# A change to a kernel

A Trainium2 kernel in raw Bass. Each change is traced through the code before it is run; then its result is given, and at the end why.

## The inputs

From the reference program:

~~~python
D_MODEL = 1024
BATCH = 1
SEQ = 256
DEPTH = 1
N_META = 16
MIX_WIDTH = D_MODEL
POOL_WIDTH = MIX_WIDTH // 2
POOL_WINDOWS = (2, 4, 8, 16)
N_POOL_GROUPS = 4
POOL_GROUP = POOL_WIDTH // N_POOL_GROUPS
GLA_HEADS = 4
GLA_VDIM = MIX_WIDTH - POOL_WIDTH
GLA_HEAD_V = GLA_VDIM // GLA_HEADS
GLA_KDIM = GLA_VDIM // 2
GLA_HEAD_K = GLA_KDIM // GLA_HEADS
GATE_RANK = 16
GATE_NORMALIZER = 16.0
CHUNK = 64
N_GROUPS = 4
EXPERTS_PER_GROUP = 4
N_EXPERTS = N_GROUPS * EXPERTS_PER_GROUP
TOP_K_IN_GROUP = 2
EXPERT_HIDDEN = D_MODEL // 4
EPS = 1e-6
IN_COLS = POOL_WIDTH + 2 * GLA_KDIM + 2 * GLA_VDIM + GATE_RANK
SPLIT_POINTS = (POOL_WIDTH,
                POOL_WIDTH + GLA_KDIM,
                POOL_WIDTH + 2 * GLA_KDIM,
                POOL_WIDTH + 2 * GLA_KDIM + GLA_VDIM,
                POOL_WIDTH + 2 * GLA_KDIM + 2 * GLA_VDIM)
DEPTH_2 = 2
GRID_W = 64
CTX_LEN = 256
HEAD_DIM = 64
MIX_WIDTH_2 = D_MODEL
A_HEADS = 6
A_KV = 2
A_WINDOW = 128
A_BLOCK = 128
def setup_inputs(seed=0):
    out = dict(first_inputs(seed))
    for name, value in second_inputs(seed + 1).items():
        if name != "x":
            out[name + "_2"] = value
    return out
def setup_inputs(seed=0):
    import zlib
    import numpy as np
    out = dict(_drawn_inputs(seed))
    spreads = {}
    factors = {'b_router_group': 6.407,
     'b_router_expert': 8.0,
     'b_ada_2': 2.781,
     'norm_ffn1_2': 8.0,
     'norm_mix_2': 8.0,
     'q_norm_glob_2': 8.0,
     'k_norm_glob_2': 8.0,
     'sink_win_2': 8.0,
     'rpb_nbr_2': 8.0,
     'norm_ffn2_2': 8.0,
     'norm_final_2': 2.821}
    for name, (base, spread) in spreads.items():
        noise = np.random.default_rng([zlib.crc32(name.encode()), seed]).standard_normal(out[name].shape)
        drawn = base * np.exp(spread * noise) if base else spread * noise
        out[name] = __import__('jax').numpy.asarray(drawn.astype(out[name].dtype))
    for name, factor in factors.items():
        out[name] = (out[name] * factor).astype(out[name].dtype)
    return out
~~~

## The kernel

This version passes the check below. Parts that the changes do not touch are left out, as marked.

~~~python
from contextlib import ExitStack
import numpy as np
import concourse.bass as bass
from concourse import mybir
ALU = mybir.AluOpType
ACT = mybir.ActivationFunctionType
F32 = mybir.dt.float32
F32R = mybir.dt.float32r
AX_X = mybir.AxisListType.X
P = 128
D = 1024
KD = D // P
N_META, SEQ, CTX = 16, 256, 256
# ... lines 14 to 30 left out
A_HEADS, B_HEADS, C_HEADS = 6, 4, 6
HEADS = A_HEADS + B_HEADS + C_HEADS
KA, VA, KB, VB, KC, VC = 8, 9, 10, 11, 12, 15
# ... lines 34 to 37 left out
UNIT = 16 * P
# ... lines 39 to 46 left out
def shape_constants():
# ... lines 48 to 64 left out
    inv = np.float32(10000.0) ** (-np.arange(n_freq, dtype=np.float32) / n_freq)
# ... lines 66 to 82 left out
        self.sem, self.base = sem, base
    def at(self, n):
        return self.base + n
# ... lines 86 to 88 left out
def program(nc, a, out):
    with ExitStack() as ctx:
# ... lines 91 to 93 left out
        def signal(role, total):
            if role not in counted:
                counted[role] = [sem(role), 0]
            s, base = counted[role]
            counted[role][1] += total
            return Signal(s, base)
# ... lines 100 to 128 left out
        root_one = sb("root_one", [P, 1])
        ident, ones_d = base[:, 0:128], base[:, 128:256]
        one, eps, rank = base[:, 256:257], base[:, 257:258], base[:, 258:262]
# ... lines 132 to 155 left out
                    ("prob", [P, 3, 4], F32), ("combT", [16, T1], F32), ("lgT", [20, T1], F32),
                    ("comb_hi", [16, T1], F32R), ("comb_lo", [16, T1], F32R), ("pick", [16, 16], F32R)])
        R3 = carve([("hf_hi", [P, FFN_F, T2], F32R), ("hf_lo", [P, FFN_F, T2], F32R)])
        R4 = carve([("proj2", [P, PROJ2, T2], F32), ("k_sw", [P, 2, T2], F32), ("vt", [P, 5, 4, P], F32),
                    ("s", [P, 3, 2, T2], F32), ("pT", [P, 2, 2, T2], F32), ("bias_rev", [P, 2, C_HEADS * SEQ], F32),
                    ("att", [P, 1408], F32), ("sink", [P, A_HEADS], F32), ("neg_sink", [P, A_HEADS], F32),
                    ("st", [P, 3, 4, 4], F32)])
        RO = carve([("o_rows", [P, 2, D], F32)])
        x_rows, meta_rows, ctx_rows, vec_rows, bada_rows = R0.values()
        (proj1, glr_raw, glr_hi, glr_lo, glr, wgu, win_a, win_b, cnt, poolw, lga, lgb, qz, kt, kend, v_tok, k_tok,
         sT, S) = R1.values()
        oT = RG["oT"]
        hm_hi, hm_lo, comb = R2.values()
        wr, wr_hi, wr_lo, rb, lg, r4a, r4b, r4c, oh_g, r1a, r1b, r1c, pg, r16, oh1, prob, combT, lgT, comb_hi, comb_lo, pick = RR.values()
        hf_hi, hf_lo = R3.values()
        proj2, k_sw, vt, s, pT, bias_rev, att, sink, neg_sink, st = R4.values()
# ... lines 172 to 177 left out
        def streamed(name, units, groups, elems):
            u0 = sum(x["units"] for x in stream)
            g0 = sum(x["groups"] for x in stream)
            d = dict(name=name, units=units, groups=groups, elems=elems, u0=u0, g0=g0)
            stream.append(d)
            return d
        st_in1 = streamed("in1", 8, 8, UNIT)
        st_out1 = streamed("out1", 4, 4, UNIT)
        st_moe_a = streamed("moe_a", MOE_F, MOE_F, UNIT)
        st_moe_b = streamed("moe_b", 16, 8, UNIT)
        layers = []
        for l in range(2):
            layers.append(dict(
                f1a=streamed("f1a", FFN_F, FFN_F, UNIT), f1b=streamed("f1b", 16, 8, 11 * P),
                q=streamed("q", 4, 4, UNIT), kv=streamed("kv", 5, 5, UNIT), out=streamed("out", 4, 4, UNIT),
                f2a=streamed("f2a", FFN_F, FFN_F, UNIT), f2b=streamed("f2b", 16, 8, 11 * P)))
        elems_of = [x["elems"] for x in stream for _ in range(x["units"])]
        N_UNITS = len(elems_of)
# ... lines 196 to 198 left out
        hi_done = signal("hi_done", 0)
        lo_done = signal("lo_done", 0)
        unit_done = signal("unit_done", 0)
        acc_free = signal("acc_free", 0)
        ada_full = [sem("ada_full_0"), sem("ada_full_1")]
        ada_mac = signal("ada_mac", 0)
        ada_sum = signal("ada_sum", 0)
        mod_done = signal("mod_done", 0)
        dve_chain = signal("dve_chain", 0)
        act_chain = signal("act_chain", 0)
        pool_chain = signal("pool_chain", 0)
        pe_chain = signal("pe_chain", 0)
        ld_rows, ld_x, ld_ctx = sem("ld_rows"), sem("ld_x"), sem("ld_ctx")
        ld_small = sem("ld_small")
        ld_router, ld_att, ld_bias, st_out = sem("ld_router"), sem("ld_att"), sem("ld_bias"), sem("st_out")
        N_ROWS = 1 + len(VEC) + 2 + 2
        norms = []
        for name in ("mix1", "ffn1", "end1", "l0a", "l0b", "l0c", "l1a", "l1b", "l1c", "end2"):
            norms.append(dict(name=name, sq=signal("norm_sq", 8), ms=signal("norm_ms", 8), root=signal("norm_root", 1),
                              rstd=signal("norm_rstd", 1), t=signal("norm_t", 8), w=signal("norm_w", 8),
                              hi=signal("norm_hi", 0 if "end" in name else 8),
                              lo=signal("norm_lo", 0 if "end" in name else 8)))
        norm_of = {n["name"]: n for n in norms}
        def ffn_signals(n, weighted=False):
            return dict(silu=signal("silu", n), comb=signal("weighted", n if weighted else 0), hi=signal("hidden_hi", n),
                        lo=signal("hidden_lo", n))
# ... lines 225 to 228 left out
        turned = signal("turned", 12)
        rows_out = signal("rows_out", 12)
        y_ready = [signal("y_ready", 8)]
        ev = {k: sem("ev_" + k) for k in (
            "low_zero", "low_split", "low_sum", "low_out", "win_zero", "windows", "z_sum", "z_ln", "b_sum", "exps",
            "keys", "pooled_sum", "pooled_out", "chunk_turned", "chunk_rows", "scores", "scores_out", "causal",
            "o_sum", "o_out", "chunk_state", "state", "silu_r", "o_sq", "o_ms", "o_root", "r_split", "gla_out", "gla_hi", "gated", "logits", "logits_out", "logits_turned", "g_shift", "g_exp",
            "e_shift", "e_exp", "shares", "shares_turned", "shares_out", "share_sum", "share_out", "share_out_odd")}
        def row(h, m, c0, c1):
            return h[:, m, c0:c1] if isinstance(m, int) else h[:, bass.ds(m, 1), c0:c1].rearrange("p o t -> p (o t)")
# ... lines 239 to 242 left out
        for l in range(2):
            n = len(score_units(l))
            pairs = 16 if l == 0 else 8
            attn.append(dict(
                units=score_units(l), pairs=pairs, pre_sq=signal("at_pre_sq", 3), pre_pe=signal("at_pre_pe", 15),
# ... lines 248 to 254 stand in the diff
               2: [("norm", KB), ("value", VB), ("rope", 3)], 3: [("rope", 4), ("rope", KB)], 4: [("value", VC)],
               5: [("value", VC + 1), ("value", VC + 2)]}
# ... lines 257 to 261 left out
        def taken_with(tile):
            return 0 if tile < KA else (tile - KA) // 2 + 1
        def score_banks(l, i):
            return 2 * ((layers[l]["out"]["g0"] + i) % 2)
        def queries_of(t):
            return ((0, SEQ), (SEQ, T2)) if t is None else ((0, T2),)
        def pair_done(l, i):
            u = attn[l]["units"]
            return u[i][1] != 0
        def pair_index(l, i):
            return i if attn[l]["units"][i][1] is None else (8 if l == 0 else 0) + attn[l]["units"][i][0]
        def y_cols(l, i):
            c0 = SEQ if attn[l]["units"][i][1] is None else 0
            return slice(c0, c0 + 256)
        def kind(n):
            return "A" if n < A_HEADS else "B" if n < A_HEADS + B_HEADS else "C"
        def key_tile(n):
# ... lines 279 to 282 left out
            kv = n // 3 if kind(n) == "A" else (n - A_HEADS) // 2
            which = 0 if kind(n) == "A" else 1
            if HD * kv == off:
                return proj2[off:off + HD, KA if which == 0 else KB, :]
            return k_sw[off:off + HD, which, :]
        def value_cols(n, j):
            if kind(n) == "A":
                t, kv = 0, n // 3
            elif kind(n) == "B":
                t, kv = 1, (n - A_HEADS) // 2
            else:
                m = n - A_HEADS - B_HEADS
                t, kv = 2 + m // 2, m % 2
# ... lines 296 to 312 left out
        def _(sp):
# ... lines 314 to 333 left out
            def linear(stg, w, col0=0, units=None):
                wv = w.rearrange("(k p) n -> p k n", p=P)
                for i in units or range(stg["units"]):
                    def parts(r, i=i):
                        v = r.rearrange("p (k n) -> p k n", k=KD)
                        c = col0 + 2 * P * i
                        return [(v[:, 0:4, :], wv[:, 0:4, c:c + 2 * P]), (v[:, 4:8, :], wv[:, 4:8, c:c + 2 * P])]
                    unit(stg["u0"] + i, (stg["u0"] + i) % 2, parts)
# ... lines 342 to 392 left out
            for l in range(2):
# ... lines 394 to 403 left out
                sp.dma_start(att[:, :], a["att"]).then_inc(ld_att, 16)
                sp.dma_start(sink[:, :], a["sink_win_2"][l:l + 1, :].to_broadcast([P, A_HEADS])).then_inc(ld_att, 16)
# ... lines 406 to 414 left out
                linear(L["kv"], a["w_in_2"][l], D, range(3, 5))
                linear(L["out"], a["w_out_2"][l])
# ... lines 417 to 421 left out
        def _(act):
            chain = [0]
            def link(ins):
                chain[0] += 1
                ins.then_inc(act_chain.sem, 1)
                act.wait_ge(act_chain.sem, chain[0])
            def split_hi(u, slot, elems):
                if isinstance(u, int) and u >= N_UNITS:
                    return
                act.wait_ge(raw_full[slot], 32 * (u // 2) + 32 if isinstance(u, int) else u * 16 + (32 - 16 * slot))
                need(act, unit_done, u - 1)
                nc.scalar.copy(w_hi[:, slot, 0:elems], raw[:, slot, 0:elems]).then_inc(hi_done.sem, 1)
            def next_hi(stg, i, j, per=4):
                u = stg["u0"] + per * i + j + 2
                slot = (stg["u0"] + j) % 2
                if isinstance(u, int):
                    if u < N_UNITS:
                        split_hi(u, slot, elems_of[u])
                else:
                    split_hi(u, slot, stg["elems"])
# ... lines 442 to 451 left out
            def square(nm, k, slot, h, T, first=0):
                n = norm_of[nm]
# ... lines 454 to 460 stand in the diff
                    if squares and i:
                        act.wait_ge(acc_free.sem, acc_free.at(stg["g0"] + i))
# ... lines 463 to 469 stand in the diff
            def norm(nm, after, h, T, first=0, scale=None, shift=None, dest=None, splits=((0, None),), rows_squared=KD,
                     behind=None):
# ... lines 472 to 476 left out
                nc.scalar.activation(rstd[:, 0:T], ps[:, 5, 0:T], ACT.Sqrt, bias=eps).then_inc(n["root"].sem, 1)
                for k in range(KD):
# ... lines 479 to 482 left out
                    for q, (c0, c1) in enumerate(splits):
                        ins = nc.scalar.activation(o[:, c0:c1], tmp_a[:, k % 2, c0:c1], ACT.Identity, scale=scale(k, q),
                                                   bias=shift(k, q) if shift else 0.0)
                    ins.then_inc(n["w"].sem, 1)
                    if behind:
                        act.wait_ge(n["w"].sem, n["w"].at(k + 1))
                        behind(k)
            def ffn_up(stg, sig, T, n_units, hi, l, ada):
                first, per = ADA[ada] if ada else (0, 0)
                plan = ada_plan(per)
                def step(i, j, work):
# ... lines 494 to 498 left out
                    act.wait_ge(unit_done.sem, stg["u0"] + n + 1)
# ... lines 500 to 542 left out
            nc.scalar.activation(lga[:, :, :], lga[:, :, :], ACT.Ln, bias=one).then_inc(ev["z_ln"], 1)
# ... lines 544 to 546 left out
            for t in range(2):
                for c0, n in CHUNKS:
                    ins = nc.scalar.activation(kend[:, t, c0:c0 + n], lgb[:, t, c0:c0 + n], ACT.Exp, scale=-1.0,
                                               bias=lgb[:, t, c0 + n - 1:c0 + n])
# ... lines 551 to 560 left out
            for h in range(4):
                nc.scalar.activation(proj1[:, 4 + h, :], ps[:, h, 0:T1], ACT.Sqrt, scale=float(D // P),
                                     bias=eps).then_inc(ev["o_root"], 1)
# ... lines 564 to 570 left out
            nc.scalar.activation(r4b[:, :, :], r4a[:, :, :], ACT.Exp).then_inc(ev["g_exp"], 1)
            act.wait_ge(ev["e_shift"], 1)
            nc.scalar.activation(prob[:, :, :], r4c[:, :, :], ACT.Exp).then_inc(ev["e_exp"], 1)
# ... lines 574 to 579 left out
            norm("end1", end_of(st_moe_b), h1, SEQ, first=N_META, scale=lambda k, q: vec[:, fin + k:fin + k + 1], dest=h2, splits=((0, SEQ),), rows_squared=KD - 1,
                 behind=lambda k: square("l0a", k, k % 2, h2, T2))
# ... lines 582 to 586 left out
            for l in range(2):
                L, A = layers[l], attn[l]
                last = l == 1
                TQ = SEQ if last else T2
                modulated(f"l{l}a", layers[0]["f2b"] if last else st_moe_b, l, 0, T2, KD - 1 if last else KD)
                ffn_up(L["f1a"], L["sig"][0], T2, FFN_F, hf_hi, l, "l1_f1a" if last else "f1a")
                ffn_down(L["f1b"], 0, None if last else "f1b", (f"l{l}b", h2, T2))
                modulated(f"l{l}b", L["f1b"], l, 3, T2, KD - 1)
                linear(L["q"], ada=None if last else "q")
                def pre_square(t):
                    i = NORM_TILES.index(t)
                    Tn = T2 if t == KB else TQ
                    act.wait_ge(acc_free.sem, acc_free.at(L["kv"]["g0"] + taken_with(t)))
# ... lines 600 to 602 left out
                def pre_work(i):
# ... lines 604 to 606 left out
                    for x in PRE.get(i, []):
# ... lines 608 to 611 left out
                        if what == "norm":
                            Tn = T2 if t == KB else TQ
                            ins = nc.scalar.activation(tmp_b[:, NORM_TILES.index(t) % 2, 0:Tn], ps[:, pre_bank(x), 0:Tn],
                                                       ACT.Sqrt, scale=1.0 if t == KB else float(HD), bias=eps)
                        else:
                            ins = nc.scalar.copy(vt[:, V_TILES.index(t), :, :],
                                                 ps[:, pre_bank(x), :].rearrange("p (t d) -> p t d", t=4))
# ... lines 619 to 630 stand in the diff
                    j, t = A["units"][i]
                    b, x, nq = score_banks(l, i), i % 3, len(queries_of(t))
                    act.wait_ge(A["logits"].sem, A["logits"].at(i + 1))
                    if i >= 3:
                        act.wait_ge(A["turned"].sem, A["turned"].at(i - 2))
                    for h in range(2):
                        for q, (c0, c1) in enumerate(queries_of(t)):
                            e = h * nq + q
                            ins = nc.scalar.activation(s[:, x, h, c0:c1], ps[:, b + h, c0:c1], ACT.Exp,
                                                       bias=st[:, x, 1, e:e + 1], accum_out=st[:, x, 2, e:e + 1])
                    if kind(2 * j) == "A":
                        ins = nc.scalar.activation(st[:, x, 3, 0:2 * nq], st[:, x, 3, 0:2 * nq], ACT.Exp)
                    ins.then_inc(A["exped"].sem, 1)
                def outs(i):
                    act.wait_ge(A["turned"].sem, A["turned"].at(i + 1))
                    nc.scalar.copy(pT[:, i % 2, 0, :], ps[:, 4, :]).then_inc(A["pt_first"].sem, 1)
                def yhi(i):
# ... lines 648 to 660 stand in the diff
                ffn_down(L["f2b"], 1, None if last else "f2b", ("end2", h2, SEQ) if last else ("l1a", h2, T2))
            fin = VEC["final2"][0]
            norm("end2", end_of(layers[1]["f2b"]), h2, SEQ, scale=lambda k, q: vec[:, fin + k:fin + k + 1], dest=h2, splits=((0, SEQ),),
                 rows_squared=KD - 1)
        @block.vector
        def _(dve):
            chain = [0]
            def link(ins):
                chain[0] += 1
                ins.then_inc(dve_chain.sem, 1)
                dve.wait_ge(dve_chain.sem, chain[0])
            tt, ts, stt = nc.vector.tensor_tensor, nc.vector.tensor_scalar, nc.vector.scalar_tensor_tensor
            def split_lo(u, slot, elems):
                dve.wait_ge(hi_done.sem, u + 1)
                tt(w_lo[:, slot, 0:elems], raw[:, slot, 0:elems], w_hi[:, slot, 0:elems].bitcast(F32),
                   ALU.subtract).then_inc(lo_done.sem, 1)
            def next_lo(stg, i, j, per=4):
                u = stg["u0"] + per * i + j + 2
                slot = (stg["u0"] + j) % 2
                if isinstance(u, int):
                    if u < N_UNITS:
                        split_lo(u, slot, elems_of[u])
                else:
                    split_lo(u, slot, stg["elems"])
            def ada_quarter(j, quarter):
                slot = quarter % 2
                dve.wait_ge(ada_full[slot], 32 * j + 16 * (quarter // 2) + 16)
                for kk in range(2):
                    k = 2 * quarter + kk
                    for v in range(2):
                        if k == 0:
                            if v == 0:
                                need(dve, ada_sum, j)
                            ins = ts(ada_acc[:, v, :], ada_w[:, slot, kk, :], sc_c[:, k, v:v + 1], None, ALU.mult)
                        else:
                            dve.wait_ge(ada_mac.sem, 16 * j + 2 * k + v - 1)
                            ins = stt(out=ada_acc[:, v, :], in0=ada_w[:, slot, kk, :], scalar=sc_c[:, k, v:v + 1],
                                      in1=ada_acc[:, v, :], op0=ALU.mult, op1=ALU.add)
                        ins.then_inc(ada_mac.sem, 1)
            def ada_out(j):
# ... lines 701 to 703 left out
                tt(mod[:, v, :], ps[:, 4, 0:2 * nj].rearrange("p (t v) -> p t v", v=2), b_ada[:, v, :],
                   ALU.add).then_inc(mod_done.sem, 1)
            def norm(nm, h, T, first=0, split=True):
                n = norm_of[nm]
                dve.wait_ge(n["root"].sem, n["root"].at(1))
                nc.vector.reciprocal(rstd[:, 0:T], rstd[:, 0:T]).then_inc(n["rstd"].sem, 1)
                dve.wait_ge(n["rstd"].sem, n["rstd"].at(1))
                def t_row(k):
                    if k >= 2:
                        dve.wait_ge(n["w"].sem, n["w"].at(k - 1))
                    tt(tmp_a[:, k % 2, 0:T], h[:, k, first:first + T], rstd[:, 0:T], ALU.mult).then_inc(n["t"].sem, 1)
# ... lines 715 to 721 left out
            def ffn_up(stg, sig, T, n_units, ada, weighted=False):
                first, per = ADA[ada] if ada else (0, 0)
                plan = ada_plan(per)
                def step(i, j, work):
# ... lines 726 to 732 left out
                    if weighted:
                        e = 2 * i + j // 2
                        ce = comb[:, e, :] if isinstance(e, int) else comb[:, bass.ds(e, 1), :].rearrange("p o t -> p (o t)")
                        tt(tmp_a[:, j % 2, 0:T], tmp_a[:, j % 2, 0:T], ce, ALU.mult).then_inc(sig["comb"].sem, 1)
                        dve.wait_ge(sig["comb"].sem, sig["comb"].at(n + 1))
                    need(dve, sig["lo"], n - 1)
                    tt(tmp_b[:, j % 2, 0:T], tmp_a[:, j % 2, 0:T], ps[:, 2 * (g % 2) + 1, 0:T], ALU.mult).then_inc(acc_free.sem, 1)
# ... lines 740 to 748 left out
                if ada and n_units % 4 == 0:
                    ada_out(first + per * nb - 1)
                for j in range(n_units % 4):
                    step(nb, j, False)
                    if j == 0 and ada:
                        ada_out(first + per * nb - 1)
            def ffn_down(stg, add, ada):
                first, per = ADA[ada] if ada else (0, 0)
                plan = ada_plan(per)
                def body(i):
                    for j in range(4):
# ... lines 760 to 763 left out
                        if j % 2:
                            m = 2 * i + j // 2
                            dve.wait_ge(unit_done.sem, stg["u0"] + 4 * i + j + 1)
                            add(m, ps[:, 2 * ((stg["g0"] + j // 2) % 2), :]).then_inc(acc_free.sem, 1)
# ... lines 768 to 771 left out
                if ada:
                    ada_out(first + per * 4 - 1)
            def add_plain(m, acc):
                return tt(row(h1, m, 0, T1), acc[:, 0:T1], row(h1, m, 0, T1), ALU.add)
            def add_gated(T):
                def add(m, acc):
                    for v in range(T // SEQ):
                        c0 = SEQ * v
                        g = gate[:, m, v:v + 1] if isinstance(m, int) else gate[:, bass.ds(m, 1), v:v + 1].rearrange("p o t -> p (o t)")
                        ins = stt(out=row(h2, m, c0, c0 + SEQ), in0=acc[:, c0:c0 + SEQ], scalar=g,
# ... lines 782 to 788 stand in the diff
                    work, complete = ada_of_unit(ada, i)
                    if complete is not None:
                        ada_out(complete)
                    u, g = stg["u0"] + i, stg["g0"] + i
                    dve.wait_ge(unit_done.sem, u + 1)
# ... lines 794 to 800 stand in the diff
            dve.wait_ge(turned.sem, turned.at(1))
            nc.vector.tensor_copy(vec[:, :], ps[:, 0, 0:VEC_ROWS]).then_inc(rows_out.sem, 1)
# ... lines 803 to 818 left out
            split_lo(0, 0, UNIT)
            split_lo(1, 1, UNIT)
# ... lines 821 to 825 left out
            linear(st_in1, to_proj1, "in1")
# ... lines 827 to 832 left out
            link(tt(win_b[:, :, 1:n], win_a[:, :, 1:n], win_a[:, :, 0:n - 1], ALU.add))
            link(tt(win_a[:, 1:4, 3:n], win_b[:, 1:4, 3:n], win_b[:, 1:4, 1:n - 2], ALU.add))
            link(tt(win_b[:, 2:4, 7:n], win_a[:, 2:4, 7:n], win_a[:, 2:4, 3:n - 4], ALU.add))
            link(tt(win_a[:, 3:4, 15:n], win_b[:, 3:4, 15:n], win_b[:, 3:4, 7:n - 8], ALU.add))
            for g, w in enumerate((win_b, win_a, win_b, win_a)):
                ins = tt(w[:, g, PAD:n], w[:, g, PAD:n], cnt[:, g, :], ALU.mult)
            link(ins)
            for g, w in enumerate((win_b, win_a, win_b, win_a)):
# ... lines 841 to 862 left out
            tt(kt[:, :, :], kt[:, :, :], proj1[:, 6:8, :], ALU.mult).then_inc(ev["keys"], 1)
# ... lines 864 to 872 left out
            for n, (c0, L) in enumerate(CHUNKS):
                dve.wait_ge(ev["scores"], n + 1)
# ... lines 875 to 898 left out
            stt(out=proj1[:, 12:16, :], in0=oT[:, :, :], scalar=vec[:, gw:gw + 1], in1=proj1[:, 12:16, :], op0=ALU.mult,
                op1=ALU.mult).then_inc(ev["gated"], 1)
            dve.wait_ge(ev["gated"], 1)
            for h in range(4):
                dve.wait_ge(ev["o_root"], h + 1)
                link(nc.vector.reciprocal(proj1[:, 4 + h, :], proj1[:, 4 + h, :]))
                tt(oT[:, h, :], proj1[:, 12 + h, :], proj1[:, 4 + h, :], ALU.mult).then_inc(ev["gla_out"], 1)
# ... lines 906 to 952 left out
            for t in range(3):
                ins = tt(r16[:, t, :].rearrange("p (g k) -> p g k", g=4),
                         oh_g[:, t, :].rearrange("p (g o) -> p g o", o=1).to_broadcast([P, 4, 4]),
                         r4a[:, t, :].rearrange("p (o k) -> p o k", o=1).to_broadcast([P, 4, 4]), ALU.mult)
# ... lines 957 to 971 left out
            def modulation(l, nw, m, after):
# ... lines 973 to 976 left out
                for v in range(2):
                    ins = stt(out=coef[:, :, v], in0=mod[:, t0 + 8:t0 + 16, v], scalar=1.0, in1=vec[:, w0:w0 + 8],
                              op0=ALU.add, op1=ALU.mult)
                link(ins)
            def gates(l, m, by):
                t0 = 72 * l + 8 * m + 16
                need(dve, mod_done, {0: 6, 3: 12, 6: 18}[m] + ADA_CHUNKS * l)
                link(ts(gate[:, :, :], mod[:, t0:t0 + 8, :], by, None, ALU.mult))
            for l in range(2):
                L, A = layers[l], attn[l]
                last = l == 1
                TQ = SEQ if last else T2
                modulation(l, "ffn1", 0, layers[0]["f2b"] if last else st_moe_b)
                norm(f"l{l}a", h2, T2)
                ffn_up(L["f1a"], L["sig"][0], T2, FFN_F, "l1_f1a" if last else "f1a")
                gates(l, 0, 0.5)
                ffn_down(L["f1b"], add_gated(T2), None if last else "f1b")
                modulation(l, "mix", 3, L["f1b"])
                norm(f"l{l}b", h2, T2)
                gates(l, 3, 1.0)
# ... lines 997 to 1002 stand in the diff
                        if what == "norm":
                            k = NORM_TILES.index(t)
                            Tn = T2 if t == KB else TQ
                            dve.wait_ge(A["pre_act"].sem, A["pre_act"].at(pre_count(("norm", "value"), n + 1)))
                            nc.vector.reciprocal(tmp_b[:, k % 2, 0:Tn], tmp_b[:, k % 2, 0:Tn]).then_inc(A["pre_inv"].sem, 1)
                            dve.wait_ge(A["pre_inv"].sem, A["pre_inv"].at(k + 1))
                            w0 = VEC["k_norm" if t == KB else "q_norm"][0] + l
                            stt(out=proj2[:, t, 0:Tn], in0=proj2[:, t, 0:Tn], scalar=vec[:, w0:w0 + 1],
                                in1=tmp_b[:, k % 2, 0:Tn], op0=ALU.mult, op1=ALU.mult).then_inc(A["normed"].sem, 1)
                        elif what == "rope":
                            dve.wait_ge(A["pre_pe"].sem, A["pre_pe"].at(n + 1))
                            tt(tmp_a[:, 0, 0:SEQ], proj2[:, t, 0:SEQ], cos, ALU.mult)
                            tt(tmp_a[:, 1, 0:SEQ], ps[:, pre_bank(x), 0:SEQ], sin, ALU.mult).then_inc(A["rot"].sem, 1)
                            dve.wait_ge(A["rot"].sem, A["rot"].at(pre_count(("rope",), n + 1)))
# ... lines 1017 to 1026 stand in the diff
                    top, low, shifted = st[:, x, 0, 0:2 * nq], st[:, x, 1, 0:2 * nq], st[:, x, 3, 0:2 * nq]
                    def by_head(v):
                        return v.rearrange("p (h q) -> p h q", h=2)
                    dve.wait_ge(A["scores"].sem, A["scores"].at(i + 1))
                    link(nc.vector.reduce_max(top, ps[:, b:b + 2, :].rearrange("p h (q k) -> p (h q) k", q=nq), AX_X))
                    if kind(2 * j) == "A":
                        ns, sk = [v[:, 2 * j:2 * j + 2].rearrange("p (h o) -> p h o", o=1).to_broadcast([P, 2, nq])
                                  for v in (neg_sink, sink)]
                        link(stt(out=by_head(low), in0=by_head(top), scalar=-1.0, in1=ns, op0=ALU.mult, op1=ALU.min))
                        tt(by_head(shifted), by_head(low), sk, ALU.add).then_inc(A["logits"].sem, 1)
                    else:
                        ts(low, top, -1.0, None, ALU.mult).then_inc(A["logits"].sem, 1)
                def sums(i):
                    j, t = A["units"][i]
                    x, n = i % 3, 2 * len(queries_of(t))
                    dve.wait_ge(A["exped"].sem, A["exped"].at(i + 1))
# ... lines 1043 to 1048 stand in the diff
                def ylo(i):
                    p = pair_index(l, i)
                    dve.wait_ge(A["yhi"].sem, A["yhi"].at(p + 1))
# ... lines 1052 to 1066 stand in the diff
                            m, c0 = 2 * i + t, SEQ * v
                            ins = stt(out=h2[:, m, c0:c0 + SEQ], in0=acc[:, t, c0:c0 + SEQ], scalar=gate[:, m, v:v + 1],
                                      in1=h2[:, m, c0:c0 + SEQ], op0=ALU.mult, op1=ALU.add)
                    return ins
                linear(L["out"], add_h2, None if last else "out")
                modulation(l, "ffn2", 6, L["out"])
                norm(f"l{l}c", h2, TQ)
                ffn_up(L["f2a"], L["sig"][1], TQ, FFN_F, None if last else "f2a")
                gates(l, 6, 0.5)
                ffn_down(L["f2b"], add_gated(TQ), None if last else "f2b")
# ... lines 1077 to 1081 left out
        def _(pool):
            chain = [0]
            def link(ins):
                chain[0] += 1
                ins.then_inc(pool_chain.sem, 1)
                pool.wait_ge(pool_chain.sem, chain[0])
# ... lines 1088 to 1110 left out
            for n, (c0, L) in enumerate(CHUNKS):
# ... lines 1112 to 1120 left out
            for l in range(2):
# ... lines 1122 to 1126 left out
                pool.wait_ge(ld_att, (l + 1) * 32)
                pool.wait_ge(ld_bias, (l + 1) * 16 * GRID_H * C_HEADS)
                by_head = bias_rev[:, :, :].rearrange("p q (h k) -> p (q h) k", k=SEQ)
                tt(by_head, by_head, nbr_mask.rearrange("p (o k) -> p o k", o=1).to_broadcast([P, 2 * C_HEADS, SEQ]),
                   ALU.add).then_inc(A["bias"].sem, 1)
# ... lines 1132 to 1141 stand in the diff
        @block.tensor
        def _(pe):
            mm = nc.tensor.matmul
            def turn(dst, src, n):
                return nc.tensor.transpose(dst, src, ident[0:n, 0:n])
            def products(acc, slot, cols, moving, T, first, last):
                n = len(moving)
                for i, (c, (m_hi, m_lo)) in enumerate(zip(cols, moving)):
# ... lines 1150 to 1152 left out
                    ins = mm(acc, w2, m_hi, start=False, stop=(last and i == n - 1))
# ... lines 1154 to 1180 left out
            def linear(stg, T, ready=None, squares=None, ada=None, tail=None, behind=None, i0=0):
                for i in range(i0, stg["units"]):
                    u, g = stg["u0"] + i, stg["g0"] + i
                    begin(u, g)
                    two_tiles(u, g % 2, lambda t, k: 2 * P * k + P * t, T, ready if i == 0 else None)
                    if i == 0 and tail is not None:
                        ada_sums(tail)
                    complete = ada_of_unit(ada, i)[1]
                    if complete is not None:
                        ada_sums(complete)
                    if behind:
                        behind(i)
                    if squares and i:
                        for k in (2 * i - 2, 2 * i - 1):
                            mean_square(squares, k, k % 2, T, k == 0, False)
# ... lines 1196 to 1207 left out
                    two_tiles(stg["u0"] + j, (stg["g0"] + j) % 2, lambda t, k: 8 * P * t + P * k, T,
                              ready if isinstance(i, int) and i == 0 and j == 0 else None)
# ... lines 1210 to 1297 left out
            for n, (c0, L) in enumerate(CHUNKS):
# ... lines 1299 to 1308 left out
                ins.then_inc(ev["scores"], 1)
# ... lines 1310 to 1359 left out
            for l in range(2):
                L, A = layers[l], attn[l]
                last = l == 1
# ... lines 1363 to 1368 left out
                def pre_work(i):
                    for x in PRE.get(i, []):
                        what, t = x
                        n, bank = PRE_ORDER.index(x), pre_bank(x)
                        if n == 0:
                            pe.wait_ge(ld_att, (l + 1) * 32)
# ... lines 1375 to 1379 left out
                        pe.wait_ge(acc_free.sem, acc_free.at(L["kv"]["g0"] + taken_with(t)))
# ... lines 1381 to 1392 left out
                linear(L["kv"], T2, tail=None if last else 15, behind=pre_work)
                N = len(A["units"])
                def ready_for(i):
                    j, t = A["units"][i]
# ... lines 1397 to 1402 left out
                    if i < 2:
                        pe.wait_ge(acc_free.sem, acc_free.at(L["kv"]["g0"] + 4 + i))
                def scores(i):
                    j, t = A["units"][i]
                    b = score_banks(l, i)
                    ready_for(i)
                    if i >= 2:
                        pe.wait_ge(A["exped"].sem, A["exped"].at(i - 1))
                    edged = t is not None and kind(2 * j) != "B"
                    if t is None:
                        for q in range(2):
                            for h in range(2):
                                off, c = HD * h, SEQ + P * q
                                ins = mm(ps[:, b + h, SEQ * q:SEQ * q + SEQ], proj2[off:off + HD, j, c:c + P],
                                         key_tile(2 * j + h)[:, SEQ:T2], start=True, stop=True)
                    else:
                        for h in range(2):
                            off, c = HD * h, P * t
                            ins = mm(ps[:, b + h, :], proj2[off:off + HD, j, c:c + P], key_tile(2 * j + h), start=True,
                                     stop=not edged)
                        if kind(2 * j) == "C":
                            pe.wait_ge(A["bias"].sem, A["bias"].at(1))
                        for h in range(2 if edged else 0):
                            if kind(2 * j) == "A":
                                c0 = P * (1 - t)
                                ins = mm(ps[:, b + h, c0:c0 + P], ident, win_edge[t], start=False, stop=True)
                            else:
                                m = 2 * j + h - A_HEADS - B_HEADS
                                ins = mm(ps[:, b + h, 0:SEQ], mirror, bias_rev[:, t, SEQ * m:SEQ * m + SEQ], start=False, stop=True)
# ... lines 1432 to 1437 stand in the diff
                            done = A["pt_second" if h else "pt_first"]
                            pe.wait_ge(done.sem, done.at(i))
                        if t is None:
                            for k in range(2):
                                for q in range(2):
                                    ins = turn(ps[:, 4 + h, SEQ * k + P * q:SEQ * k + P * q + P],
                                               s[:, x, h, SEQ * q + P * k:SEQ * q + P * k + P], P)
                        else:
                            for k in range(4):
                                ins = turn(ps[:, 4 + h, P * k:P * k + P], s[:, x, h, P * k:P * k + P], P)
                    ins.then_inc(A["turned"].sem, 1)
                def values(i):
                    j, t = A["units"][i]
                    p, x = pair_index(l, i), i % 2
                    pe.wait_ge(A["pt_first"].sem, A["pt_first"].at(i + 1))
                    pe.wait_ge(A["pt_second"].sem, A["pt_second"].at(i + 1))
                    if p >= 2 and t != 1:
                        pe.wait_ge(A["ylo"].sem, A["ylo"].at(p - 1))
                    n, k0, c0 = (SEQ, 2, 0) if t is None else (P, 0, P * t)
                    kts = T2 // n
                    for k in range(kts):
                        for h in range(2):
                            ins = mm(ps[HD * h:HD * h + HD, 6 + p % 2, c0:c0 + n], value_cols(2 * j + h, k0 + k),
                                     pT[:, x, h, n * k:n * k + n], start=(k == 0), stop=(k == kts - 1))
                    if pair_done(l, i):
                        ins.then_inc(A["o"].sem, 1)
                u_out, g_out = L["out"]["u0"], L["out"]["g0"]
                def open_out(k0, k1):
                    for k in range(k0, k1):
                        if k == 0:
                            begin(u_out, g_out)
                            pe.wait_ge(A["exped"].sem, A["exped"].at(N - 1))
                        pe.wait_ge(A["ylo"].sem, A["ylo"].at(A["pairs"] - KD + k + 1))
                        for t in range(2):
                            ins = products(ps[:, 2 * (g_out % 2) + t, 0:TQ], u_out % 2, [2 * P * k + P * t],
                                           rows_of(u_hi, u_lo, k, 1, TQ), TQ, k == 0, k == KD - 1)
                    if k1 == KD:
# ... lines 1475 to 1483 stand in the diff
                        open_out(0, 2)
                    if i == N + 1:
# ... lines 1486 to 1495 stand in the diff
                ffn_up(L["f2a"], TQ, FFN_F, norm_of[f"l{l}c"]["lo"], None if last else "f2a")
                ffn_down(L["f2b"], L["sig"][1], TQ, 11, hf_hi, hf_lo, FFN_F, None if last else "f2b",
                         "end2" if last else "l1a", TQ)
# ... lines 1499 to 1542 left out
~~~

## The check

Each version is built for the chip and then run in the instruction-level simulator with its race detector on. The run must end, and the outputs must be finite and agree with the reference within bounds. A version can fail by a data race, a semaphore race, a deadlock, NaN or inf, wrong values, a read of memory that it has not written, or a refusal by the build. The simulator fills memory that was never written with NaN and refuses most reads of bytes that still belong to an earlier tile.

## Change 1, to the kernel above

~~~diff
--- before.py
+++ after.py
@@ -248,7 +248,7 @@
                 pre_act=signal("at_pre_act", 8), pre_inv=signal("at_pre_inv", 3), normed=signal("at_normed", 3),
                 rot=signal("at_rotated", 7), roped=signal("at_roped", 7), k_sw=signal("at_k_sw", 2),
                 bias=signal("at_bias", 1), scores=signal("at_scores", n), logits=signal("at_logits", n),
-                exped=signal("at_exped", n), inv=signal("at_inv", n), probs=signal("at_probs", n),
+                exped=signal("at_exped", n), inv=signal("at_inv", n), halved=signal("at_first_probs", n), probs=signal("at_probs", n),
                 turned=signal("at_turned", n), pt_first=signal("at_pt_first", n), pt_second=signal("at_pt_second", n),
                 o=signal("at_o", pairs), yhi=signal("at_yhi", pairs), ylo=signal("at_ylo", pairs)))
         PRE = {0: [("rope", 0), ("rope", 1), ("rope", 2)], 1: [("norm", 3), ("norm", 4), ("value", VA), ("rope", KA)],
@@ -454,7 +454,7 @@
                 if not isinstance(k, int) or k >= 2:
                     act.wait_ge(n["ms"].sem, n["ms"].at(k - 1))
                 nc.scalar.activation(tmp_b[:, slot, 0:T], row(h, k, first, first + T), ACT.Square).then_inc(n["sq"].sem, 1)
-            def linear(stg, squares=None, ada=None, behind=None):
+            def linear(stg, squares=None, ada=None, behind=None, keep_last=False):
                 for i in range(stg["units"]):
                     for c, quarter in ada_of_unit(ada, i)[0]:
                         ada_load(0, c, quarter)
@@ -463,7 +463,7 @@
                         for k in (2 * i - 2, 2 * i - 1):
                             square(squares[0], k, k % 2, *squares[1:])
                     u = stg["u0"] + i + 2
-                    if u < N_UNITS:
+                    if u < N_UNITS and not (keep_last and i == stg["units"] - 1):
                         split_hi(u, u % 2, elems_of[u])
                     if behind:
                         behind(i)
@@ -619,12 +619,14 @@
                         ins.then_inc(A["pre_act"].sem, 1)
                     if i == 1:
                         pre_square(KB)
-                    if i in (2, 4):
-                        w, t = ((0, KA), (1, KB))[i // 2 - 1]
+                    if i in (2, 3):
+                        w, t = ((0, KA), (1, KB))[i - 2]
                         act.wait_ge(A["roped"].sem, A["roped"].at(4 if i == 2 else 7))
                         nc.scalar.copy(k_sw[0:HD, w, :], proj2[HD:P, t, :])
                         nc.scalar.copy(k_sw[HD:P, w, :], proj2[0:HD, t, :]).then_inc(A["k_sw"].sem, 1)
-                linear(L["kv"], behind=pre_work)
+                    if i == 3:
+                        nc.scalar.activation(root_one[:, :], one, ACT.Exp)
+                linear(L["kv"], behind=pre_work, keep_last=True)
                 pre_work(5)
                 N = len(A["units"])
                 def exps(i):
@@ -648,13 +650,16 @@
                     p = pair_index(l, i)
                     act.wait_ge(A["o"].sem, A["o"].at(p + 1))
                     nc.scalar.copy(u_hi[:, A["units"][i][0], y_cols(l, i)], ps[:, 6 + p % 2, 0:256]).then_inc(A["yhi"].sem, 1)
-                for i in range(N + 3):
+                for i in range(N + 4):
                     if i < N:
                         exps(i)
-                    if 2 <= i < N + 2:
-                        outs(i - 2)
-                    if i >= 3 and pair_done(l, i - 3):
-                        yhi(i - 3)
+                    if i == 1:
+                        u = L["out"]["u0"] + 1
+                        split_hi(u, u % 2, UNIT)
+                    if 3 <= i < N + 3:
+                        outs(i - 3)
+                    if i >= 4 and pair_done(l, i - 4):
+                        yhi(i - 4)
                 linear(L["out"], (f"l{l}c", h2, TQ), ada=None if last else "out")
                 modulated(f"l{l}c", L["out"], l, 6, TQ, KD - 2)
                 ffn_up(L["f2a"], L["sig"][1], TQ, FFN_F, hf_hi, 1, None if last else "f2a")
@@ -782,7 +787,7 @@
                                   in1=row(h2, m, c0, c0 + SEQ), op0=ALU.mult, op1=ALU.add)
                     return ins
                 return add
-            def linear(stg, take, ada=None, tail=None, behind=None):
+            def linear(stg, take, ada=None, tail=None, behind=None, keep_last=False):
                 for i in range(stg["units"]):
                     if i == 0 and tail is not None:
                         ada_out(tail)
@@ -794,7 +799,7 @@
                     take(i, ps[:, 2 * (g % 2):2 * (g % 2) + 2, :]).then_inc(acc_free.sem, 1)
                     for c, quarter in work:
                         ada_quarter(c, quarter)
-                    if u + 2 < N_UNITS:
+                    if u + 2 < N_UNITS and not (keep_last and i == stg["units"] - 1):
                         split_lo(u + 2, u % 2, elems_of[u + 2])
                     if behind:
                         behind(i)
@@ -997,6 +1002,9 @@
                 linear(L["q"], lambda i, acc: ts(proj2[:, 2 * i:2 * i + 2, 0:TQ], acc[:, :, 0:TQ], HD ** -0.5, None, ALU.mult),
                        None if last else "q")
                 def pre_work(i):
+                    if i == 0:
+                        dve.wait_ge(ld_att, (l + 1) * 32)
+                        link(ts(neg_sink[:, :], sink[:, :], -1.0, None, ALU.mult))
                     for x in PRE.get(i, []):
                         what, t = x
                         n = PRE_ORDER.index(x)
@@ -1017,10 +1025,8 @@
                             tt(proj2[:, t, 0:SEQ], tmp_a[:, 0, 0:SEQ], tmp_a[:, 1, 0:SEQ], ALU.add).then_inc(A["roped"].sem, 1)
                             dve.wait_ge(A["roped"].sem, A["roped"].at(pre_count(("rope",), n + 1)))
                 linear(L["kv"], lambda i, acc: nc.vector.tensor_copy(proj2[:, 8 + 2 * i:10 + 2 * i, :], acc),
-                       tail=None if last else 15, behind=pre_work)
+                       tail=None if last else 15, behind=pre_work, keep_last=True)
                 N = len(A["units"])
-                dve.wait_ge(ld_att, (l + 1) * 32)
-                link(ts(neg_sink[:, :], sink[:, :], -1.0, None, ALU.mult))
                 def logits(i):
                     j, t = A["units"][i]
                     b, x, nq = score_banks(l, i), i % 3, len(queries_of(t))
@@ -1043,6 +1049,10 @@
                     if kind(2 * j) == "A":
                         link(tt(st[:, x, 2, 0:n], st[:, x, 2, 0:n], st[:, x, 3, 0:n], ALU.add))
                     nc.vector.reciprocal(st[:, x, 0, 0:n], st[:, x, 2, 0:n]).then_inc(A["inv"].sem, 1)
+                    dve.wait_ge(A["inv"].sem, A["inv"].at(i + 1))
+                    for q, (c0, c1) in enumerate(queries_of(t)):
+                        ins = ts(s[:, x, 0, c0:c1], s[:, x, 0, c0:c1], st[:, x, 0, q:q + 1], None, ALU.mult)
+                    ins.then_inc(A["halved"].sem, 1)
                 def outs(i):
                     dve.wait_ge(A["turned"].sem, A["turned"].at(i + 1))
                     nc.vector.tensor_copy(pT[:, i % 2, 1, :], ps[:, 5, :]).then_inc(A["pt_second"].sem, 1)
@@ -1052,15 +1062,18 @@
                     j = A["units"][i][0]
                     tt(u_lo[:, j, y_cols(l, i)], ps[:, 6 + p % 2, 0:256], u_hi[:, j, y_cols(l, i)].bitcast(F32),
                        ALU.subtract).then_inc(A["ylo"].sem, 1)
-                for i in range(N + 3):
+                for i in range(N + 4):
                     if i < N:
                         logits(i)
                     if 1 <= i < N + 1:
                         sums(i - 1)
-                    if 2 <= i < N + 2:
-                        outs(i - 2)
-                    if i >= 3 and pair_done(l, i - 3):
-                        ylo(i - 3)
+                    if i == 2:
+                        u = L["out"]["u0"] + 1
+                        split_lo(u, u % 2, UNIT)
+                    if 3 <= i < N + 3:
+                        outs(i - 3)
+                    if i >= 4 and pair_done(l, i - 4):
+                        ylo(i - 4)
                 def add_h2(i, acc):
                     for t in range(2):
                         for v in range(TQ // SEQ):
@@ -1132,10 +1145,8 @@
                 for i, (j, t) in enumerate(A["units"]):
                     x, nq = i % 3, len(queries_of(t))
                     pool.wait_ge(A["inv"].sem, A["inv"].at(i + 1))
-                    for h in range(2):
-                        for q, (c0, c1) in enumerate(queries_of(t)):
-                            e = h * nq + q
-                            ins = nc.gpsimd.tensor_scalar(s[:, x, h, c0:c1], s[:, x, h, c0:c1], st[:, x, 0, e:e + 1], None, ALU.mult)
+                    for q, (c0, c1) in enumerate(queries_of(t)):
+                        ins = nc.gpsimd.tensor_scalar(s[:, x, 1, c0:c1], s[:, x, 1, c0:c1], st[:, x, 0, nq + q:nq + q + 1], None, ALU.mult)
                     ins.then_inc(A["probs"].sem, 1)
                 norm(f"l{l}c", TQ)
                 ffn_up(layers[l]["sig"][1], TQ, FFN_F, hf_hi, hf_lo)
@@ -1432,6 +1443,7 @@
                     ins.then_inc(A["scores"].sem, 1)
                 def turns(i):
                     t, x = A["units"][i][1], i % 3
+                    pe.wait_ge(A["halved"].sem, A["halved"].at(i + 1))
                     pe.wait_ge(A["probs"].sem, A["probs"].at(i + 1))
                     for h in range(2):
                         if i >= 1:
@@ -1475,9 +1487,10 @@
                         ins.then_inc(unit_done.sem, 1)
                 scores(0)
                 pre_work(5)
+                scores(1)
+                scores(2)
                 pe.wait_ge(A["pre_act"].sem, A["pre_act"].at(8))
-                scores(1)
-                for i in range(2, N + 3):
+                for i in range(3, N + 4):
                     if i < N:
                         scores(i)
                     if i == N:
@@ -1486,10 +1499,10 @@
                         open_out(2, 4)
                     if i == N + 2:
                         open_out(4, 6)
-                    if i < N + 2:
-                        turns(i - 2)
-                    if i >= 3:
-                        values(i - 3)
+                    if i < N + 3:
+                        turns(i - 3)
+                    if i >= 4:
+                        values(i - 4)
                 open_out(6, KD)
                 linear(L["out"], TQ, squares=f"l{l}c", ada=None if last else "out", i0=1)
                 norm(f"l{l}c", TQ, KD - 2)
~~~

### Trace

1. The hunks in order:
- Signals: adds `halved` under role `at_first_probs`, total `n`.
- ACT `linear`: `keep_last` skips the `split_hi` of the last trip.
- ACT `pre_work`: the `k_sw` copy of KB moves from trip 4 to 3; a dummy Exp writes `root_one`.
- ACT attention loop: `N + 4` trips; `split_hi(out.u0 + 1)` at trip 1; `outs(i - 3)`, `yhi(i - 4)`.
- DVE `linear`: the same `keep_last`.
- DVE `pre_work`: `neg_sink` is computed at trip 0 instead of after kv.
- DVE `sums`: head 0 of `s` is scaled here, with `halved` incremented.
- DVE loop: `split_lo` at trip 2, `outs` and `ylo` one trip later.
- Pool: only head 1 of `s` is scaled.
- PE `turns`: an extra wait on `halved`.
- PE loop: `scores(1)` and `scores(2)` come first, then `turns(i - 3)`, `values(i - 4)`.

2. `halved`. One increment per unit, on the last `ts` of the unit; `turns(i)` waits `at(i + 1)`. Layer 1's base follows from `counted`. For `t` None there are two `ts`, on columns 0:256 and 256:512; DVE is in order, so the last increment covers both. Counts agree.

3. `keep_last`. Does the skipped unit still get split once, in order? kv has 5 units, so trip 4 would split `kv.u0 + 6`, which is `out.u0 + 1`, and that is the `u` of both new calls. `split_hi` keeps `need(act, unit_done, u - 1)`, which covers the last kv unit in the same slot; `split_lo` waits `hi_done` at `u + 1`. `open_out` runs unit `out.u0`, split at kv trip 3, so nothing in the attention loop needs the late unit. DVE trip 2 waits on ACT trip 1, which needs only `logits(1)`. No cycle here.

4. `k_sw` at trip 3. Seven ropes: three in `PRE[0]`, one in `PRE[1]`, one in `PRE[2]`, two in `PRE[3]`. The seventh is made by DVE's `pre_work(3)`, fed by PE's `behind(3)`. ACT's `PRE[3]` holds no norm or value, and its split of `kv.u0 + 5` precedes `behind(3)`, so ACT at trip 3 owes the other engines nothing before `roped` reaches 7. It can be met.

5. `root_one` and `neg_sink`. `root_one` is `[P, 1]`, `one` is a column of `base`; the operands are legal for ScalarE. Other uses of `root_one` are in lines left out. `neg_sink` waits `ld_att` at `(l + 1) * 32`, which PE's `pre_work` at `n == 0` already needs for rope 0, so the wait adds no new dependency. `link` finishes it before any `logits`.

6. DVE scaling in `sums`. `reciprocal(...).then_inc(A["inv"].sem, 1)` is followed by `dve.wait_ge(A["inv"].sem, A["inv"].at(i + 1))`, so the scalar is landed; the Trainium skill says a same-engine read after write can otherwise be stale. The index `q` is right for head 0, `nq + q` for head 1. `s[:, x, 0]` comes from ACT under `exped`. The operands overlap exactly in place. Closed by the wait.

7. Slot life of `s`. `exps(i)` waits `turned.at(i - 2)`, meaning `turns(i - 3)`, which shares slot `x`. PE's trip `i` does `scores(i)` and then `turns(i - 3)`; the latter needs `pt_first.at(i - 3)`, made by ACT's `outs(i - 4)` at trip `i - 1`. For i = 3, `turns(0)` needs only `halved` 1 and `probs` 1. No deadlock, and `s` is protected.

8. `pT` has two slots. `outs(i)` follows `turns(i)` at PE trip `i + 3`; `values(i - 2)` was at trip `i + 2`. PE's matmuls complete in order, so slot `i % 2` is free.

9. Slot life of `st`: three slots as well. `st[:, x, 0]` is written by `reduce_max(top, ...)` in `logits`, then by the reciprocal, and is read by Pool: `st[:, x, 0, nq + q:nq + q + 1]` in unit `i`. What holds `logits(i + 3)` back until Pool has read unit `i`? Only `dve.wait_ge(A["scores"].sem, A["scores"].at(i + 1))` stands in `logits`.
Before the change PE ran `turns(i)` in trip `i + 2`, ahead of `scores(i + 3)`, and `turns(i)` waits `probs.at(i + 1)`. The scores wait thus carried Pool's completion.
After it, trip `i + 3` runs `scores(i + 3)` first and `turns(i)` second.

10. Real numbers, i = 0 against 3, slot 0. PE: `scores(0)`, `scores(1)`, `scores(2)`, the wait on `pre_act` 8, `scores(3)`, `turns(0)`. `scores(3)` waits `exped.at(2)`, that is `exps(1)`, which waits on no `turned` because `i >= 3` is false. DVE before `logits(3)`: `logits(2)`, `sums(1)`, `split_lo`; none waits for Pool, and `outs(0)` comes after `logits(3)`. Pool's unit 0 multiply waits only on `inv` 1. Thus `reduce_max` of unit 3 into `st[:, 0, 0, 0:2 * nq]` and Pool's read of `st[:, 0, 0, nq + q]` of unit 0 have no order. Pool's reader lies inside the written range whichever `nq` each unit has (2 or 4 columns written; Pool reads column 1, or 2 and 3, and with `nq` equal these overlap).

11. Middle trip, i = 10 against 13. DVE's last evidence of Pool is `outs(9)` at trip 12, which waits `turned.at(10)`, so `turns(9)`, so `probs` of unit 9. `scores(13)` waits `exps(11)`, which waits `turns(8)`. Unit 10 is still uncovered; the gap recurs in each slot. Lines 1397 to 1402 of `ready_for` are left out; nothing printed gives such a wait there.

12. Remaining places. `open_out(4, 6)` at trip `N + 2` needs pair 5 of the last eight; its second unit is `N - 5`, whose `values` ran at trip `N - 1`. `exped.at(N - 1)` guards banks 2 * (g_out % 2). The `probs` scaling of head 1 and the PE's `turns` agree on both waits.

13. The forecast: the build and the waits run through, without a cycle. The three-slot `st` lost the order between Pool's read of a reciprocal and the `reduce_max` three units later, since `turns` slipped behind `scores`. In practice Pool may often finish in time, but nothing orders the two, so the race detector is expected to report a data race on `st`, first at unit 3 of layer 0.

Verdict before the run: it fails with a data race (chance of passing: 10 in 100).

### Result

The version failed with a data race.

~~~text
RaceCondition: Single-core race (core 0)
WRITE(st_110) without proper synchronization with prior op READ(st_110) which is Pool instruction #105, but this WRITE is only synchronized with Pool instructions through #103.
Prior Instruction I-7555 :  PL TensorScalarPtr wait:S[at_inv]>=1 out=[dt.float32@s_104_set+512:[[3072, 128], [1, 256]]] in=[dt.float32@s_104_set+512:[[3072, 128], [1, 256]], dt.float32@st_110_set+2:[[48, 128], [1, 1]]] op0=AluOpType.mult reverse0=False op1=AluOpType.bypass reverse1=False apply_transpose=False is_tensor_scalar_addr=False is_scalar_tensor_tensor=False is_tensor_tensor_scan=False negate_second_output=False 
Current Instruction I-5316 : DVE TensorReduce wait:S[at_scores]>=4 out=[dt.float32@st_110_set:[[48, 128], [1, 4]]] in=[dt.float32@ps_set:[[4096, 128], [256, 4], [1, 256]]] op=AluOpType.max axis=AxisListType.X  update:S[dve_chain]++1
~~~

## Trying a fix

Steps 9 and 10 found this. `at_scores` >= 4 marks DVE's `logits(3)`, writing columns 0 to 3 of `st` slot 0; Pool #105 (`at_inv` >= 1), unit 0, reads column 2. DVE knows Pool only through #103. `logits` must wait for the slot's earlier `probs`.

~~~diff
--- before.py
+++ after.py
@@ -1034,4 +1034,6 @@
                     def by_head(v):
                         return v.rearrange("p (h q) -> p h q", h=2)
+                    if i >= 3:
+                        dve.wait_ge(A["probs"].sem, A["probs"].at(i - 2))
                     dve.wait_ge(A["scores"].sem, A["scores"].at(i + 1))
                     link(nc.vector.reduce_max(top, ps[:, b:b + 2, :].rearrange("p h (q k) -> p (h q) k", q=nq), AX_X))
~~~

`probs.at(i - 2)` counts unit `i - 3`, the last user of the slot, including both Pool multiplies when `nq` is 2. Its `inv` comes from `sums(i - 3)` in DVE trip `i - 2`, so the wait closes no cycle. The other rows of `st` remain ordered through `exped` and `logits`. The remaining risk is a second fault behind this one, likely in the early `scores(1)` and `scores(2)` or in left-out lines. Chance of passing: 85 in 100.

The patched version passed the check.

The pass confirms that the added wait orders Pool's read before the slot's next `reduce_max`, with no cycle and no second fault reported; the patched version was not run on a chip. It cures the fault and keeps every hunk, giving up only the freedom of `logits(i)` to run before Pool finishes unit `i - 3`. The wait need not stand in `logits` itself: PE's earlier order also served. No hunk was tested alone.

## Why change 1 failed

The rule is in the code: a slot's next writer needs a wait chain from each earlier reader on another engine. Before the change `turns`, which waits on `probs`, stood ahead of that writer's `scores` on PE, so the scores wait carried Pool's completion.

The Trainium skill, in "Trainium Architecture — The Big Picture", calls unsynchronised access to the same memory by independent engines a real hazard, so a Pool running late on a chip could scale head 1 by a later unit's row maximum; this was not run.

The trace in hindsight. The forecast was right. Steps 9 and 10 decided it, naming the pair, slot and engines, and step 13 the first place, unit 3 of layer 0.

Step 3 is false in "which needs only `logits(1)`": ACT's `split_hi` at trip 1 also waits on `raw_full` and `unit_done`. No cycle follows from that.

Step 10 is false in "whichever `nq` each unit has": a unit with `nq` 2 read at columns 2 and 3 does not meet a write of 0:2 from a unit with `nq` 1. The reported pair has `nq` 2 on both sides and overlaps.

Step 12's pair and unit order rests on `score_units`, left out. The patched version's pass bears out, in the simulator, the finding of steps 3, 4 and 7 that the waits can be met.

To carry over. When a pipelined loop moves a consumer behind the next producer, as `turns` behind `scores` here, list every buffer whose reuse relied on that order, scalars such as `st` included, and find for each slot a wait chain, direct or through other engines, from each reader on another engine to the next writer.
